# A change to a kernel

A Trainium2 kernel in raw Bass. Each change is traced through the code before it is run; then its result is given, and at the end why.

## The inputs

From the reference program:

~~~python
D_MODEL = 1024
BATCH = 1
SEQ = 256
DEPTH = 2
N_HEADS = 16
N_KV_GROUPS = 2
HEADS_PER_GROUP = N_HEADS // N_KV_GROUPS
HEAD_DIM = 64
N_KV_PARTS = 6
N_BRANCH = 3
L_CMP = 32
STRIDE_CMP = 16
L_SLC = 64
N_SEL = 16
WINDOW = 512
Q_CHUNK = 64
CONV_WIDTH = 31
FFN_HIDDEN = -(-(8 * D_MODEL) // (3 * 256)) * 256
EPS = 1e-6
NEG = -1e30
FORCE = 1e9
DEPTH_2 = 1
N_MEM = 256
D_MIX = D_MODEL
ML_HEADS = 4
ML_DH = D_MIX // 2 // ML_HEADS
ML_W = ML_HEADS * ML_DH
ML_CHUNK = 64
CONV_W = 4
FX_HEADS = 8
FX_DH = (D_MIX - ML_W) // FX_HEADS
FX_W = FX_HEADS * FX_DH
Q_BLOCK = 128
X_HEADS = 4
X_DH = D_MODEL // X_HEADS
D_FF = 4 * D_MODEL
IN_SIZES = (2 * ML_W, ML_W, ML_W, ML_HEADS, ML_HEADS, FX_W, FX_W, FX_W, FX_HEADS)
IN_COLS = 4 * ML_W + 2 * ML_HEADS + 3 * FX_W + FX_HEADS
_drawn_inputs = setup_inputs
def setup_inputs(seed=0):
    out = dict(first_inputs(seed))
    for name, value in second_inputs(seed + 1).items():
        if name != "x":
            out[name + "_2"] = value
    return out
def setup_inputs(seed=0):
    import zlib
    import numpy as np
    out = dict(_drawn_inputs(seed))
    spreads = {}
    factors = {'a_ln_b': 3.12,
     'cmp_pos_k': 8.0,
     'b_norm': 4.921,
     'ml_conv_b_2': 8.0,
     'ml_b_i_2': 64.0,
     'ml_b_f_2': 34.936,
     'fx_b_f_2': 26.168,
     'ln_x_2': 5.077,
     'ln_mem_2': 3.583}
    for name, (base, spread) in spreads.items():
        noise = np.random.default_rng([zlib.crc32(name.encode()), seed]).standard_normal(out[name].shape)
        drawn = base * np.exp(spread * noise) if base else spread * noise
        out[name] = __import__('jax').numpy.asarray(drawn.astype(out[name].dtype))
    for name, factor in factors.items():
        out[name] = (out[name] * factor).astype(out[name].dtype)
    return out
~~~

## The kernel

This version passes the check below. Parts that the changes do not touch are left out, as marked.

~~~python
from contextlib import ExitStack
import concourse.bass as bass
from concourse import mybir
F32 = mybir.dt.float32
F32R = mybir.dt.float32r
ACT = mybir.ActivationFunctionType
ALU = mybir.AluOpType
AX = mybir.AxisListType
P = 128
S, D = 256, 1024
TT = S // P
KT = D // P
# ... lines 13 to 18 left out
HEADS, GROUPS, DH = 16, 2, 64
NCMP = 15
MLH, MLD = 4, 128
FXH = 8
XH = 4
D_FF = 4 * D
# ... lines 25 to 31 stand in the diff
        ("ml_conv_b_2", 8), ("ln_x_2", 8), ("ln_mem_2", 8), ("ln2_2", 8)]
CONV, FFN0, NSA, FFN1, MID, IN2, MEM, CROSS, FF, LAST = range(10)
def build_kernel(nc, a, out):
# ... lines 35 to 40 left out
    with ctx:
# ... lines 42 to 45 left out
        def sem(name):
            return ctx.enter_context(nc.semaphore(name))
# ... lines 48 to 51 left out
        xn = halves("xn", [P, KT, S])
        ffa = halves("ffa", [P, 4, S])
        act = sb("act", [P, 7184])
        actf = act[:, :]
# ... lines 56 to 59 left out
        qT = sb("qT", [P, KT, S])
        qTf = qT[:, :, :].rearrange("p a b -> p (a b)")
# ... lines 62 to 76 left out
        soft = sb("soft", [P, 3, 800])
# ... lines 78 to 99 left out
        bank = [ctx.enter_context(nc.psum_tensor(f"bank{i}", [P, 512], F32)) for i in range(8)]
# ... lines 101 to 104 left out
        rows_r = softf[:, 2048:2048 + S]
# ... lines 106 to 109 left out
        pw2_row = qT[0:1, 0:4, :].rearrange("p a b -> p (a b)")
        QUAD, NQ = 32, P // 32
        ROUNDS, SPAN = 8, S + 28
        CONV_DVE = [0, 1]
        CONV_PE = [2, 3, 4, 5, 6, 7]
        RING = 3
        u_rows = nc.dram_tensor("u_rows", (KT, P, PAD + S), F32, kind="Internal").ap()
        quad_u = actf[:, 0:RING * NQ * SPAN].rearrange("p (r a x) -> p r a x", a=NQ, x=SPAN)
        at = RING * NQ * SPAN
        quad_w = actf[:, at:at + RING * NQ * ROUNDS * QUAD].rearrange("p (r a j c) -> p r a j c", a=NQ, j=ROUNDS, c=QUAD)
        quad_taps = ptf[:, 512:512 + NQ * KT * ROUNDS].rearrange("p (a f j) -> p a f j", a=NQ, f=KT)
        quad_one = ptf[:, 768:768 + QUAD]
        window = ptf[:, 0:2 * 32 * 2 * NCMP].rearrange("p (b l g n) -> p b l g n", b=2, l=32, g=GROUPS)
        BIAS = 416
        biases = actf[:, 0:HEADS * BIAS].rearrange("p (h c) -> p h c", c=BIAS)
        k2 = vf[:, 0:1024].rearrange("p (g b k) -> p g b k", g=GROUPS, b=2)
        vtok = vf[:, 1024:1536].rearrange("p (t b c) -> p t b c", t=TT, b=2)
        memk = actf[:, 0:2048].rearrange("p (f m) -> p f m", m=S)
        memv = actf[:, 2048:4096].rearrange("p (t c) -> p t c", t=TT)
        MLV = MLD + 1
        mlv = actf[:, 4096:4096 + TT * MLH * MLV].rearrange("p (t h c) -> p t h c", t=TT, c=MLV)
        mlo = actf[:, 5136:6160].rearrange("p (t c) -> p t c", t=TT)
        fxv = actf[:, 6160:7184].rearrange("p (t c) -> p t c", t=TT)
        row = scaled[0:FXH, :, :].rearrange("p a b -> p (a b)").rearrange("p (r t) -> p r t", t=S)
        memraw = actf[:, 0:2048].rearrange("p (t n) -> p t n", t=TT)
        uf = u[:, :, :].rearrange("p a b -> p (a b)")
# ... lines 136 to 142 stand in the diff
        cmp_hid = u[0:DH, 5:7, PAD:PAD + S].rearrange("p g (e j o n) -> p g e j o n", e=2, j=4, o=2)
        cmp_hid_g = u[0:DH, 5:7, PAD:PAD + S].rearrange("p g (e c) -> p g e c", e=2)
        cmp_k = u[:, 7, PAD:PAD + 2 * 2 * 16].rearrange("p (g e n) -> p g e n", g=GROUPS, e=2)
# ... lines 146 to 210 left out
        cmp_shifted = sem("cmp_shifted")
        cmp_exp = sem("cmp_exp")
        cmp_weighed = sem("cmp_weighed")
        kv_dve = sem("kv_dve")
        kv_act = sem("kv_act")
# ... lines 216 to 221 stand in the diff
        exp_done = sem("exp_done")
        dve_link = sem("dve_link")
# ... lines 224 to 231 left out
        o_ready = sem("o_ready")
# ... lines 233 to 254 left out
        chunks, chunk_of, freed, is_split, used_cols = [], {}, [], [], []
        def chunk(stage, parts, by=None, to_split=True, cols=SLOT):
# ... lines 257 to 265 left out
        def wide(stage, w, start, width, by=None):
# ... lines 267 to 301 left out
        wide("gates", a["b_w_in"][0], D, 48, (q_done, 1))
        for c in range(4):
            wide("q", a["b_w_in"][0], 256 * c, 256, (q_done, c + 2))
        residual("b_out", a["b_w_out"][0], 8)
# ... lines 306 to 323 left out
        for c in range(4):
            wide("xq", a["w_xq_2"][0], 256 * c, 256, (q_done, 5 + c + 1))
# ... lines 326 to 337 left out
        def splitter(emit):
            at = [0]
            def through(c):
                while at[0] <= min(c, len(chunks) - 1):
                    if is_split[at[0]]:
                        emit(at[0], nth[at[0]])
                    at[0] += 1
            return through
        stage_before = {FFN0: "pw2", NSA: "ffn0_out", FFN1: "b_out", MID: "ffn1_out", CROSS: "out2",
# ... lines 347 to 349 left out
        turning = [CONV, FFN0, NSA, FFN1, IN2, MEM, CROSS, FF]
        gains = {CONV: [("a_norm", 0)], FFN0: [("ffn_norm", 0)], NSA: [("kv_norm", 0), ("b_norm", 0)],
                 FFN1: [("ffn_norm", 8)], IN2: [("ln1_2", 0)], MEM: [("ln_mem_2", 0)],
# ... lines 353 to 357 left out
        h_order = [FFN0, NSA, FFN1, MID, IN2, CROSS, FF, LAST]
        residuals = [FFN0, NSA, FFN1, MID, CROSS, FF, LAST]
# ... lines 360 to 371 left out
        diag_order = [CONV, FFN0, NSA, FFN1, IN2, MEM]
        r_order = [FFN0, NSA, FFN1, IN2]
        added = {FFN0: FFN0, NSA: NSA, FFN1: FFN1, IN2: MID, CROSS: CROSS, FF: FF}
# ... lines 375 to 430 left out
        def _(pool):
# ... lines 432 to 484 left out
            for k in (NSA, FFN1, MID, IN2):
# ... lines 486 to 498 left out
        def _(sc):
# ... lines 500 to 509 left out
            def square(k, src, t, ready):
                sc.wait_ge(*ready)
# ... lines 512 to 529 left out
            def take_hi(k, which=0, ns=range(4)):
                name, off = gains[k][which]
                for n in ns:
                    if which == 0:
                        sc.wait_ge(turned, 4 * turning.index(k) + n + 1)
                    for kt in (2 * n, 2 * n + 1):
                        g = col[name] + off + kt
                        x = nc.scalar.activation(xn[0][:, kt, :], bank[n][:, S * (kt % 2):S * (kt % 2) + S], ACT.Copy,
# ... lines 538 to 558 left out
            for ft in range(KT):
# ... lines 560 to 563 left out
                nc.scalar.activation(softf[:, S * (ft % 4):S * (ft % 4) + S], bank[ft % 4][:, S:2 * S], ACT.Sigmoid,
                                     bias=vecT[:, col["a_pw1_b"] + 8 + ft:col["a_pw1_b"] + 9 + ft]
# ... lines 566 to 577 left out
            for n, ft in enumerate(CONV_PE):
                sc.wait_ge(quad_done, n + 1)
                nc.scalar.activation(v[:, ft, :], bank[4 + n % 4][:, 0:S], ACT.Identity,
                                     bias=vecT[:, col["a_dw_b"] + ft:col["a_dw_b"] + ft + 1]
                                     ).then_inc(conv_out, 1)
            for j in range(2):
                sc.wait_ge(centred, j + 1)
                nc.scalar.activation(actf[:, D * j:D * j + D], vf[:, D * j:D * j + D],
                                     ACT.Square).then_inc(squared, 1)
            sc.wait_ge(stat_done, 2)
            nc.scalar.activation(softf[:, 0:S], bank[1][:, 0:S], ACT.Sqrt, bias=eps_col[:, :]).then_inc(std_ready, 1)
            for ft in range(KT):
                sc.wait_ge(normed, ft // 2 + 1)
                nc.scalar.activation(v[:, ft, :], v[:, ft, :], ACT.Silu,
                                     bias=vecT[:, col["a_ln_b"] + ft:col["a_ln_b"] + ft + 1],
                                     scale=vecT[:, col["a_ln_g"] + ft:col["a_ln_g"] + ft + 1]
                                     ).then_inc(silu_ready, 1)
            def ffn_act(which):
                stage = f"ffn{which}"
                def hidden_hi(ft):
# ... lines 598 to 601 left out
                    nc.scalar.activation(ffa[0][:, ft % 4, :], ptf[:, b], ACT.Copy).then_inc(ffa_hi, 1)
# ... lines 603 to 615 left out
            def nsa_exp(i):
                s = scores_of(i)
                sc.wait_ge(shifted, i + 1)
                for n, piece in enumerate(NSA_PIECES):
                    x = nc.scalar.activation(s[:, piece], s[:, piece], ACT.Exp, scale=-1.0,
                                             bias=nmax[:, i % 2, n:n + 1], accum_out=rsum[:, i % 2, n:n + 1])
                x.then_inc(exp_done, 1)
            def cmp_exps(g):
                sc.wait_ge(cmp_shifted, g + 1)
                part = cmp_s[:, :, P * g:P * g + P]
                nc.scalar.activation(part, part, ACT.Exp, scale=DH ** -0.5).then_inc(cmp_exp, 1)
# ... lines 627 to 633 left out
            for g in range(GROUPS):
                for e in range(2):
                    at = (2 + g) * NCMP
                    x = nc.scalar.activation(cmp_hid[:, g, e, :, e, 0:NCMP], bank[7][0:DH, at:at + NCMP].unsqueeze(1)
                                             .broadcast_to([DH, 4, NCMP]), ACT.Silu)
            x.then_inc(kv_act, 1)
            sc.wait_ge(q_done, 1)
            for t in range(TT):
# ... lines 642 to 652 stand in the diff
                        d = slice(DH * e, DH * e + DH)
                        nc.scalar.activation(cmp_k[d, :, e, 0:NCMP], bank[7][d, 64:64 + GROUPS * NCMP]
                                             .rearrange("p (g n) -> p g n", g=GROUPS), ACT.Copy)
                    nc.scalar.activation(cmp_v[:, :, :], bank[7][:, S:2 * S].rearrange("p (g c) -> p g c", g=GROUPS),
                                         ACT.Copy).then_inc(kv_act, 1)
            def nsa_evac(i):
# ... lines 659 to 662 left out
                if i in CMP_TURN:
                    nc.scalar.activation(cmp_t[:, CMP_TURN.index(i), P:S], bank[5][:, 384:512], ACT.Copy)
                nc.scalar.activation(dst[:, 384:768], bank[5][:, 0:384], ACT.Copy).then_inc(pt_act, 1)
# ... lines 666 to 672 stand in the diff
                    if i + 2 < HEADS:
# ... lines 674 to 681 stand in the diff
            mem_src = a["mem_2"][0].rearrange("(t p) n -> p t n", p=P)
            sc.dma_start(memraw, mem_src).then_inc(mem_loaded, 16)
            sc.dma_start(gain_row[:, :], a["final_norm"].rearrange("(a n) -> a n", a=1)
                         .broadcast_to([P, D])).then_inc(gains_loaded, 16)
            boundary(FFN1)
            diagonals_of(FFN1)
# ... lines 688 to 728 left out
            def mlstm_exp(i):
                sc.wait_ge(ml_shift, i + 1)
                w = soft[:, i % 2, :]
                nc.scalar.activation(w[:, 0:S], w[:, 0:S], ACT.Exp, bias=rcol[:, 0, i:i + 1])
                nc.scalar.activation(w[:, S:3 * P], w[:, S:3 * P], ACT.Exp,
                                     bias=rcol[:, 1, i:i + 1]).then_inc(ml_exp, 1)
# ... lines 735 to 743 left out
            def fx_exp(i):
                n, s = HEADS + i, soft[:, i % 3, :]
                sc.wait_ge(shifted, n + 1)
                nc.scalar.activation(s[:, 0:P], s[:, 0:P], ACT.Exp, scale=-1.0, bias=nmax[:, i % 2, 0:1],
                                     accum_out=rsum[:, i % 2, 0:1])
                nc.scalar.activation(s[:, P:3 * P], s[:, P:3 * P], ACT.Exp, scale=-1.0,
                                     bias=nmax[:, i % 2, 1:2],
# ... lines 751 to 762 left out
            for i in range(FXH):
# ... lines 764 to 766 left out
                if i % 2 == 0 and i:
                    out_hi(HEADS + i, ffa[0][:, i // 2 - 1, :], bank[1 + 2 * ((i // 2 - 1) % 2)][:, 0:S])
# ... lines 769 to 771 left out
            out_hi(HEADS + FXH, ffa[0][:, 3, :], bank[3][:, 0:S])
            for t in range(TT):
                sc.wait_ge(ml_turned, t + 1)
                nc.scalar.activation(xn[0][:, 0:MLH, tok(t)], bank[4 + t][:, :].rearrange("p (h c) -> p h c", h=MLH),
                                     ACT.Copy).then_inc(o_hi, 1)
            boundary(CROSS)
            def x_exp(i):
                n = HEADS + FXH + i
                sc.wait_ge(shifted, n + 1)
                for t in range(TT):
                    x = nc.scalar.activation(soft[:, i % 2, S * t:S * t + S], bank[4 + i % 2][:, S * t:S * t + S],
                                             ACT.Exp, scale=rx[:, t:t + 1], bias=nmax[:, i % 2, 2 + t:3 + t],
                                             accum_out=rsum[:, i % 2, t:t + 1])
                x.then_inc(exp_done, 1)
            for b in range(4):
# ... lines 787 to 790 left out
                sc.wait_ge(q_done, 6 + b)
# ... lines 792 to 796 left out
                x.then_inc(q_ready, 1)
# ... lines 798 to 803 left out
            def x_out_hi(i):
                out_hi(HEADS + FXH + i + 1, xn[0][:, 2 * i:2 * i + 2, :].rearrange("p f t -> p (f t)"), bank[i][:, :])
# ... lines 806 to 813 left out
            for g in range(D_FF // S):
# ... lines 815 to 826 left out
                nc.scalar.activation(ffa[0][:, 2 * (g % 2):2 * (g % 2) + 2, :].rearrange("p f t -> p (f t)"),
# ... lines 828 to 832 left out
        def _(ve):
# ... lines 834 to 838 left out
            def less_hi(dst, src, hi):
                return nc.vector.tensor_tensor(dst, src, hi.bitcast(F32), ALU.subtract)
            def split(c, m):
                ve.wait_ge(split_hi, m + 1)
                n, (hi, lo) = used_cols[c], split_slot[m % SPLITS]
                less_hi(lo[:, 0:n], raw[c % RAWS][:, 0:n], hi[:, 0:n]).then_inc(split_lo, 1)
            through = splitter(split)
            def take(k, which=0, ns=range(4)):
                name, off = gains[k][which]
                for n in ns:
                    ve.wait_ge(xn_hi, xn_before[k] + 4 * which + n + 1)
                    for kt in (2 * n, 2 * n + 1):
                        g = col[name] + off + kt
                        x = nc.vector.scalar_tensor_tensor(
                            out=xn[1][:, kt, :], in0=bank[n][:, S * (kt % 2):S * (kt % 2) + S],
# ... lines 854 to 886 left out
            def copy_rows(k):
                ve.wait_ge(r_turned, r_order.index(k) + 1)
                link(nc.vector.tensor_copy(rows_r, bank[7][:, 0:S]))
            def by_rows_r(dst, src, f):
                return nc.vector.tensor_tensor(dst, src, rows_r.unsqueeze(1).broadcast_to([P, f, S]), ALU.mult)
# ... lines 892 to 969 left out
            for j in range(2):
                ve.wait_ge(squared, j + 1)
                x = nc.vector.tensor_tensor(actf[:, D * j:D * j + 512], actf[:, D * j:D * j + 512],
                                            actf[:, D * j + 512:D * j + D], ALU.add)
# ... lines 974 to 977 left out
            link(nc.vector.tensor_tensor(actf[:, 0:512], actf[:, 0:512], actf[:, D:D + 512], ALU.add))
            nc.vector.tensor_tensor(actf[:, 0:S], actf[:, 0:S], actf[:, S:2 * S], ALU.add).then_inc(squares_summed, 1)
# ... lines 980 to 985 left out
            def silu_halves(g):
                ve.wait_ge(silu_ready, 2 * g + 2)
                part = (slice(None), slice(2 * g, 2 * g + 2))
                nc.vector.tensor_copy(xn[0][part], v[part]).then_inc(silu_hi, 1)
                ve.wait_ge(silu_hi, g + 1)
                less_hi(xn[1][part], v[part], xn[0][part]).then_inc(silu_lo, 1)
# ... lines 992 to 997 left out
            def glu(which):
                stage = f"ffn{which}"
                def hidden(ft):
# ... lines 1001 to 1005 left out
                    less_hi(ffa[1][:, ft % 4, :], ptf[:, b], ffa[0][:, ft % 4, :]).then_inc(ffa_ready, 1)
                for ft in range(FT):
                    through(chunk_of[stage + "_in"][ft] + 2)
                    if ft == 0:
                        copy_rows((FFN0, FFN1)[which])
                    ve.wait_ge(up_done, UP0[stage] + ft + 1)
                    nc.vector.tensor_tensor(softf[:, S * (ft % 4):S * (ft % 4) + S], bank[ft % 4][:, 0:S], rows_r,
# ... lines 1013 to 1022 left out
            for b in range(2):
                x = nc.vector.tensor_tensor(kvs[:, b, :], bank[(4, 7)[b]][:, S * b:S * b + S], rows_r, ALU.mult)
            link(x)
            for b in range(2):
                kv = kvs[:, b, :].rearrange("p (n l) -> p l n", l=16)
                for part in range(2):
                    ls = slice(16 * part, 16 * part + 16)
                    for g in range(GROUPS):
                        half = slice(DH * g, DH * g + DH)
                        nc.vector.tensor_tensor(window[half, b, ls, g, :], kv[half, :, part:part + NCMP],
                                                posT[half, b, ls].unsqueeze(2).broadcast_to([DH, 16, NCMP]),
                                                ALU.add).then_inc(window_ready, 1)
            ve.wait_ge(kv_done, 3)
            take(NSA, 1)
            through(chunk_of["q"][0])
            for half in range(2):
                for g in range(GROUPS):
                    part = slice(DH * g, DH * g + DH)
                    nc.vector.tensor_tensor(k2[DH * half:DH * half + DH, g, :, :],
                                            bank[5][part, :].rearrange("p (b k) -> p b k", b=2),
                                            rows_r[part, :].unsqueeze(1).broadcast_to([DH, 2, S]),
                                            ALU.mult).then_inc(kv_dve, 1)
            through(chunk_of["q"][1])
            for t in range(TT):
                nc.vector.tensor_scalar(vtok[:, t, :, :].rearrange("p b c -> p (b c)"), bank[6][:, S * t:S * t + S],
                                        rstd[:, TT * NSA + t:TT * NSA + t + 1], None, ALU.mult).then_inc(kv_dve, 1)
            def q_scaled(b):
                ve.wait_ge(q_done, b + 2)
                by_rows_r(qT[:, 2 * b:2 * b + 2, :], bank[Q_BANK[b]][:, :].rearrange("p (f t) -> p f t", f=2),
                          2).then_inc(q_ready, 1)
            through(chunk_of["q"][2])
            ve.wait_ge(gates_done, 1)
            ve.wait_ge(consts_built, 9)
            link(nc.vector.tensor_scalar(gates[:, 0, 0:HEADS], gates[:, 0, 0:HEADS], valid[:, 0:1], None, ALU.mult))
            gate_of = gates[:, :, :].rearrange("p t (b h) -> p t b h", b=3)
# ... lines 1058 to 1065 stand in the diff
                if i >= 4:
                    ve.wait_ge(p_turned, i - 3)
                for n, piece in enumerate(NSA_PIECES):
                    t, branch = n // 2, n % 2
                    if t == 0:
                        src, bias = bank[i % 2][:, piece], biases[:, i, 0:P]
                    else:
                        src, bias = bank[2 + i % 2][:, S * branch:S * branch + S], biases[:, i, P:3 * P]
                    x = nc.vector.tensor_tensor_reduce(out=scores_of(i)[:, piece], in0=src, in1=bias,
                                                       scale=-DH ** -0.5, scalar=3e38, op0=ALU.add, op1=ALU.min,
                                                       accum_out=nmax[:, i % 2, n:n + 1])
                x.then_inc(shifted, 1)
# ... lines 1078 to 1091 left out
            def nsa_evac(i):
# ... lines 1093 to 1095 left out
                dst = weights_of(i)
                if i in CMP_TURN:
                    nc.vector.tensor_copy(cmp_t[:, CMP_TURN.index(i), 0:P], bank[4][:, 384:512])
                nc.vector.tensor_copy(dst[:, 0:384], bank[4][:, 0:384]).then_inc(pt_dve, 1)
            def nsa_out(ft):
                ve.wait_ge(o_hi, ft + 1)
                less_hi(xn[1][:, ft, :], bank[6 + ft % 2][:, 0:S], xn[0][:, ft, :]).then_inc(o_ready, 1)
            def nsa_normed(i):
                nsa_inverse(i)
                nsa_coef(i)
                nsa_weigh(i)
            def cmp_shift(g):
# ... lines 1108 to 1114 stand in the diff
                top = cmp_stat[:, g, 0:16].rearrange("p (t h) -> p t h", t=TT)
                link(nc.vector.tensor_reduce(top, s, AX.X, ALU.max))
                nc.vector.tensor_tensor(s, s, top.unsqueeze(3).broadcast_to([P, TT, 8, 16]),
                                        ALU.subtract).then_inc(cmp_shifted, 1)
            def cmp_weigh(g):
                ve.wait_ge(cmp_exp, g + 1)
                s = cmp_s[:, :, P * g:P * g + P].rearrange("p t (h n) -> p t h n", n=16)
                total = cmp_stat[:, g, 16:32].rearrange("p (t h) -> p t h", t=TT)
                share = cmp_stat[:, 2 + g, 0:16].rearrange("p (t h) -> p t h", t=TT)
                link(nc.vector.tensor_reduce(total, s, AX.X, ALU.add))
                link(nc.vector.reciprocal(share, total))
# ... lines 1126 to 1146 stand in the diff
                if p:
# ... lines 1148 to 1153 stand in the diff
            glu(1)
            boundary(IN2, of=FFN1)
            ve.wait_ge(gains_loaded, 32)
# ... lines 1157 to 1164 left out
            for group in range(2):
                for b in (2 * group, 2 * group + 1):
                    through(chunk_of["ml_qk"][b] + 2)
                    ve.wait_ge(in2_done, b + 1)
                    if b == 0:
                        nc.vector.tensor_tensor(u[:, 0, PAD:PAD + S], bank[0][:, 0:S], rows_r, ALU.mult)
                        x = nc.vector.tensor_tensor(u[:, 1, PAD:PAD + S], bank[7][:, S:2 * S], rows_r, ALU.mult)
# ... lines 1172 to 1200 left out
            for b in range(4):
                through(chunk_of["fx_q"][0] + b + 2)
                ve.wait_ge(in2_done, 7 + b)
                by_rows_r(qT[:, 2 * b:2 * b + 2, :], bank[b][:, :].rearrange("p (f t) -> p f t", f=2),
# ... lines 1205 to 1308 left out
            def fx_out(j):
                ve.wait_ge(o_hi, HEADS // 2 + j + 1)
                less_hi(ffa[1][:, j, :], bank[1 + 2 * (j % 2)][:, 0:S], ffa[0][:, j, :]).then_inc(o_ready, 1)
# ... lines 1312 to 1334 left out
            for t in range(TT):
                ve.wait_ge(o_hi, HEADS // 2 + FXH // 2 + t + 1)
                less_hi(xn[1][:, 0:MLH, tok(t)], bank[4 + t][:, :].rearrange("p (h c) -> p h c", h=MLH),
                        xn[0][:, 0:MLH, tok(t)]).then_inc(ml_ready, 1)
# ... lines 1339 to 1349 left out
            def x_out(i):
                ve.wait_ge(o_hi, HEADS // 2 + FXH // 2 + TT + i + 1)
                less_hi(xn[1][:, 2 * i:2 * i + 2, :].rearrange("p f t -> p (f t)"), bank[i][:, :],
                        xn[0][:, 2 * i:2 * i + 2, :].rearrange("p f t -> p (f t)")).then_inc(o_ready, 1)
# ... lines 1354 to 1370 left out
            for g in range(D_FF // S):
# ... lines 1372 to 1374 left out
                if g == 0:
                    for j in range(2):
                        at = slice(S * j, S * j + S)
                        x = nc.vector.scalar_tensor_tensor(out=ptf[:, at], in0=bank[(0, 7)[j]][:, at], scalar=0.0,
                                                           in1=softf[:, at], op0=ALU.max, op1=ALU.mult)
# ... lines 1380 to 1386 left out
                less_hi(ffa[1][f].rearrange("p f t -> p (f t)"), ptf[:, b],
                        ffa[0][f].rearrange("p f t -> p (f t)")).then_inc(ffa_ready, 1)
# ... lines 1389 to 1398 left out
        def _(te):
            mm = nc.tensor.matmul
            turn_of = [0]
            def weights(stage, n, k, unsplit=False):
                c = chunk_of[stage][n]
                assert c == turn_of[0]
                turn_of[0] += 1
                if not is_split[c]:
                    te.wait_ge(raw_loaded[c % RAWS], loads_through(c))
                    return c, raw[c % RAWS]
                te.wait_ge(*lo_count(c))
                return c, [kn(s, used_cols[c] // k, k) for s in split_slot[nth[c] % SPLITS]]
            def used(c, x):
                x.then_inc(freed[c][0], 1)
            def mm3(dst, left, right, start, stop):
                mm(dst, left[0], right[0], start=start, stop=False)
                mm(dst, left[0], right[1], start=False, stop=False)
                return mm(dst, left[1], right[0], start=False, stop=stop)
# ... lines 1417 to 1419 left out
            def turn(k, src=h):
                idx = turning.index(k)
                for t in range(TT):
                    te.wait_ge(root_diag_ready, TT * diag_order.index(k) + t + 1)
                    for kt in range(KT):
                        x = mm(bank[kt // 2][:, S * (kt % 2) + P * t:S * (kt % 2) + P * t + P],
                               src[:, t, P * kt:P * kt + P], root_diag[:, t, :], start=True, stop=True)
                        if t == TT - 1 and kt % 2:
                            x.then_inc(turned, 1)
            def turn_half(k, half):
                for t in range(TT):
                    te.wait_ge(h_ready, h_part(added[k], t, half))
                    for kt in range(4 * half, 4 * half + 4):
                        x = nc.tensor.transpose(bank[kt // 2][:, S * (kt % 2) + P * t:S * (kt % 2) + P * t + P],
                                                h[:, t, P * kt:P * kt + P], ident[:, :])
                        if t == TT - 1 and kt % 2:
# ... lines 1436 to 1441 left out
            def first_pair(k, stage, b):
                c, w = weights(stage, 0, KT)
                for half in range(2):
                    for j in range(2):
                        for kt in range(4 * half, 4 * half + 4):
                            if j == 0 and kt % 2 == 0:
                                te.wait_ge(xn_ready, xn_before[k] + kt // 2 + 1)
                            x = mm3(bank[(b, 7)[j]][:, S * j:S * j + S], part(w, ALL, kt, slice(P * j, P * j + P)),
                                    part(xn, ALL, kt, ALL), kt == 0, kt == KT - 1)
                        if half == j == 0:
                            turn_half(k, 1)
                used(c, x)
            def features(dst, w, c0, ready=None):
                for kt in range(KT):
                    if ready is not None and kt % 2 == 0:
                        te.wait_ge(xn_ready, ready + kt // 2 + 1)
                    x = mm3(dst, part(w, ALL, kt, slice(c0, c0 + P)), part(xn, ALL, kt, ALL),
                            kt == 0, kt == KT - 1)
                return x
            def tokens(dst, w, cols, t, k0=0, k1=KT, first=True, ready=None, left=None):
                for kt in range(k0, k1):
                    if ready:
                        te.wait_ge(*ready(kt))
                    x = mm3(dst, part(left, ALL, kt - k0, tok(t)) if left else part(xn, ALL, kt, tok(t)),
                            part(w, ALL, kt - k0, cols),
                            kt == 0 and first, kt == KT - 1)
                return x
            def feature_pair(stage, n, b, before=None, ready=None):
                c, w = weights(stage, n, KT)
                if before:
                    te.wait_ge(*before)
                for j in range(2):
                    x = features(bank[b][:, S * j:S * j + S], w, P * j, ready if j == 0 else None)
                used(c, x)
            def by_token(stage, n, b0, b1, each=None):
                for half in range(2):
                    c, w = weights(stage, n + half, 4)
                    for t, b in enumerate((b0, b1)):
                        x = tokens(bank[b][:, :], w, ALL, t, 4 * half, 4 * half + 4)
                        if half and each:
                            x.then_inc(each, 1)
                    if not (half and each):
                        used(c, x)
            def residual_product(stage, following, bias=False, ready=None, free=None, heads_in=None):
                for col_half in range(2):
                    for half in range(2):
                        c, w = weights(stage, 2 * col_half + half, 4)
                        for t in range(TT):
                            dst = bank[4 + 2 * t + col_half][:, :]
                            if t and free and col_half == half == 0:
                                te.wait_ge(*free)
                            if bias and half == 0:
                                mm(dst, ones[0:1, :], pw2_row[0:1, 512 * col_half:512 * col_half + 512],
                                   start=True, stop=False)
                            x = tokens(dst, w, ALL, t, 4 * half, 4 * half + 4, first=not bias,
                                       ready=ready if col_half == 0 and t == 0 else None,
                                       left=heads_in if half else None)
                            if half:
                                x.then_inc(acc_done, 1)
                        if half == 0:
                            used(c, x)
                            if col_half:
                                turn_half(following, 0)
            def down(stage, g, count, ready, following):
                c, w = weights(stage, g, 2)
                te.wait_ge(ffa_ready, ready)
                for t, half in ends(added.get(following, LAST)):
                    if following and 2 * g + 2 == count and t == half == 1:
                        turn_half(following, 0)
                    for q in range(2):
                        kt = 2 * g + q
                        x = mm3(bank[4 + 2 * t + half][:, :], part(ffa, ALL, kt % 4, tok(t)),
                                part(w, ALL, q, slice(512 * half, 512 * half + 512)),
                                kt == 0, kt == count - 1)
                    if kt == count - 1:
                        x.then_inc(acc_done, 1)
                if 2 * g + 2 < count:
                    used(c, x)
# ... lines 1520 to 1580 left out
            mm(bank[1][:, 0:S], mean_w[:, :], actf[:, 0:S], start=True, stop=True).then_inc(stat_done, 1)
            te.wait_ge(small_loaded, 16 * 6)
            residual_product("pw2", FFN0, bias=True, ready=lambda kt: (silu_lo, kt // 2 + 1))
            def ffn(k, which, following):
                stage = f"ffn{which}"
                first_pair(k, stage + "_in", 0)
                for g in range(FC + 1):
# ... lines 1588 to 1594 left out
                    if g:
                        down(stage + "_out", g - 1, FT, FT * which + 2 * g, following)
# ... lines 1597 to 1600 left out
            c, w = weights("kv", 2, KT)
            for t in range(TT):
                x = tokens(bank[6][:, S * t:S * t + S], w, ALL, t)
            used(c, x)
            te.wait_ge(window_ready, 8)
            for b in range(2):
                c, w = weights("phi", b, 1)
# ... lines 1608 to 1610 left out
                           window[:, b, l, :, :].rearrange("p g n -> p (g n)"), start=l == 0, stop=l == 31)
                used(c, x)
            lanes = [slice(0, DH), slice(DH, P)]
# ... lines 1614 to 1619 stand in the diff
                for e in range(2):
# ... lines 1621 to 1630 stand in the diff
            te.wait_ge(xn_ready, xn_before[NSA] + 8)
            c, w = weights("gates", 0, KT)
# ... lines 1633 to 1646 stand in the diff
                    te.wait_ge(kv_act, 1)
                    te.wait_ge(kv_dve, 4)
# ... lines 1649 to 1652 left out
                    for g in range(GROUPS):
                        for e in range(2):
                            at = S + P * g + DH * e
                            x = mm(bank[7][:, at:at + DH], cmp_hid_g[:, g, e, :], phi2[:, 1, :],
                                   start=True, stop=True)
                    x.then_inc(phi_done, 1)
            def nsa_turn(i):
# ... lines 1660 to 1665 left out
                if i in CMP_TURN:
                    g = CMP_TURN.index(i)
# ... lines 1668 to 1670 left out
                for b, at, src in turns:
                    x = nc.tensor.transpose(bank[b][:, at:at + P], s[:, src:src + P], ident[:, :])
                x.then_inc(p_turned, 1)
            def nsa_pv(p):
                te.wait_ge(pt_dve, 2 * p + 2)
# ... lines 1676 to 1683 stand in the diff
                w = [weights_of(2 * p + e) for e in range(2)]
                for b in range(2):
                    for e in range(2):
                        mm(dst[e], vtok[:, 0, b, d], w[e][:, 384 * b:384 * b + S], start=b == 0, stop=False)
                    for e in range(2):
                        mm(dst[e][:, P:S], vtok[:, 1, b, d], w[e][:, 384 * b + S:384 * b + 384],
# ... lines 1690 to 1701 stand in the diff
            nsa_pv(HEADS // 2 - 1)
            residual_product("b_out", FFN1, ready=lambda kt: (o_ready, kt + 1), free=(o_ready, HEADS // 2 - 1))
            ffn(FFN1, 1, IN2)
            first_pair(IN2, "ml_qk", 0)
            for b in range(1, 4):
                feature_pair("ml_qk", b, b)
                if b == 2:
# ... lines 1709 to 1717 left out
            c, w = weights("rows", 0, KT)
            for t in range(TT):
                x = tokens(bank[6][:, 16 * t:16 * t + 16], w, ALL, t)
            used(c, x)
# ... lines 1722 to 1728 left out
            for b in range(3):
                feature_pair("xkv_k", b, XKV_BANK[b], ready=xn_before[MEM] if b == 0 else None)
# ... lines 1731 to 1763 left out
            def memory_values(n):
                half, t = n // 2 % 2, n % 2
# ... lines 1766 to 1769 left out
                if t == 0:
                    now[:] = weights("xkv_v", n // 2, 4)
                c, w = now
                x = tokens(bank[4 + t][:, :], w, ALL, t, 4 * half, 4 * half + 4)
                if half:
                    x.then_inc(xkv_done, 1)
                elif t:
                    used(c, x)
            now = [None, None]
            def fx_score(i):
# ... lines 1780 to 1786 left out
                for t, cols, keys in ((0, slice(0, P), slice(0, P)), (1, slice(P, 3 * P), slice(0, S))):
                    mm(s[:, cols], qT[e, j, tok(t)], qT[e, 4 + j, keys], start=True, stop=False)
# ... lines 1789 to 1803 left out
            def fx_pv(i):
                n, j = HEADS + i, i // 2
                te.wait_ge(pt_act, n + 1)
                if i % 2 == 0 and j >= 2:
                    te.wait_ge(o_ready, HEADS // 2 + j - 1)
# ... lines 1809 to 1828 left out
            residual_product("out2", CROSS, ready=lambda kt: (ml_ready, TT) if kt < MLH else (o_ready, HEADS // 2 + kt - 3),
                             heads_in=ffa)
            def x_score(i):
                if i >= 2:
                    te.wait_ge(exp_done, HEADS + FXH + i - 1)
                for t in range(TT):
                    for k in range(2):
                        x = mm(bank[4 + i % 2][:, S * t:S * t + S], qT[:, 2 * i + k, tok(t)],
                               memk[:, 2 * i + k, :], start=k == 0, stop=k == 1)
# ... lines 1838 to 1844 stand in the diff
                    feature_pair("xq", b, b)
                else:
# ... lines 1847 to 1857 left out
            def x_pv(i):
                te.wait_ge(pt_act, HEADS + FXH + i + 1)
                for half in range(2):
                    at = S * i + P * half
                    for k in range(2):
# ... lines 1863 to 1869 stand in the diff
                x_turn(i)
                if i:
                    x_pv(i - 1)
            x_pv(XH - 1)
            residual_product("xo", FF, ready=lambda kt: (o_ready, HEADS // 2 + FXH // 2 + kt // 2 + 1))
# ... lines 1875 to 1898 left out
~~~

## The check

Each version is built for the chip and then run in the instruction-level simulator with its race detector on. The run must end, and the outputs must be finite and agree with the reference within bounds. A version can fail by a data race, a semaphore race, a deadlock, NaN or inf, wrong values, a read of memory that it has not written, or a refusal by the build. The simulator fills memory that was never written with NaN and refuses most reads of bytes that still belong to an earlier tile.

## Change 1, to the kernel above

~~~diff
--- before.py
+++ after.py
@@ -25,7 +25,7 @@
 RAWS, SPLITS = 4, 3
 SLOT = 2048
 XSCALE = (D // XH) ** -0.5
-Q_BANK = [0, 1, 4, 5]
+Q_BANK = [5, 4]
 XKV_BANK = [0, 1, 2, 6, 4, 5, 4, 5]
 VECS = [("a_norm", 8), ("a_pw1_b", 16), ("a_dw_b", 8), ("a_ln_g", 8), ("a_ln_b", 8),
         ("kv_norm", 8), ("b_norm", 8), ("ffn_norm", 16), ("final_norm", 8), ("ln1_2", 8),
@@ -136,7 +136,7 @@
         num = uf[:, 1024:1024 + TT * MLH * MLV].rearrange("p (i c) -> p i c", c=MLV)
         mlsq = uf[:, 0:TT * MLH * MLD].rearrange("p (i c) -> p i c", c=MLD)
         NSA_PIECES = [slice(0, 128), slice(128, 256), slice(288, 544), slice(544, 800)]
-        CMP_TURN = [1, 5]
+        CMP_TURN = [1, 9]
         cmp_t = u[:, 0:2, PAD:PAD + S]
         cmp_v = u[:, 2, PAD:PAD + S].rearrange("p (g c) -> p g c", g=GROUPS)
         cmp_s = u[:, 3:5, PAD:PAD + S]
@@ -216,6 +216,7 @@
         phi_done = sem("phi_done")
         q_done = sem("q_done")
         q_ready = sem("q_ready")
+        q_part = sem("q_part")
         gates_done = sem("gates_done")
         score_done = sem("score_done")
         shifted = sem("shifted")
@@ -642,11 +643,8 @@
                 x = nc.scalar.activation(gates[:, t, :], bank[4][:, 48 * t:48 * t + 48], ACT.Sigmoid,
                                          scale=rstd[:, TT * NSA + t:TT * NSA + t + 1])
             x.then_inc(gates_done, 1)
-            for b in range(4):
-                through(min(chunk_of["q"][b] + 2, chunk_of["q"][3] + 1))
-                if b == 3:
-                    nsa_exp(0)
-                    cmp_exps(0)
+            for b in range(2):
+                through(chunk_of["q"][b] + 2)
                 if b == 0:
                     sc.wait_ge(phi_done, 3)
                     for e in range(2):
@@ -666,7 +664,9 @@
             def out_hi(pv, dst, src):
                 sc.wait_ge(pv_done, pv)
                 nc.scalar.activation(dst, src, ACT.Copy).then_inc(o_hi, 1)
+            nsa_exp(0)
             nsa_exp(1)
+            cmp_exps(0)
             for p in range(HEADS // 2):
                 for i in (2 * p, 2 * p + 1):
                     nsa_evac(i)
@@ -674,8 +674,12 @@
                         nsa_exp(i + 2)
                     if i % 2 == 0 and p:
                         out_hi(2 * p, xn[0][:, p - 1, :], bank[6 + (p - 1) % 2][:, 0:S])
-                    if i == 1:
+                    if i == 5:
+                        through(chunk_of["b_out"][0])
+                    if i == 7:
                         cmp_exps(1)
+                    if i == 11:
+                        through(chunk_of["b_out"][1])
             out_hi(HEADS, xn[0][:, HEADS // 2 - 1, :], bank[7][:, 0:S])
             through(chunk_of["b_out"][2])
             sc.wait_ge(shifted, HEADS)
@@ -1058,8 +1062,6 @@
             q_scaled(0)
             through(chunk_of["q"][3])
             q_scaled(1)
-            through(chunk_of["q"][3] + 1)
-            q_scaled(2)
             def nsa_shift(i):
                 ve.wait_ge(score_done, i + 1)
                 ve.wait_ge(bias_built, i + 1)
@@ -1108,7 +1110,7 @@
                 ve.wait_ge(cmp_score, g + 1)
                 ve.wait_ge(bias_built, 8 * g + 8)
                 s = cmp_s[:, :, P * g:P * g + P].rearrange("p t (h n) -> p t h n", n=16)
-                x = nc.vector.tensor_tensor(s, bank[6 + g][:, 0:S].rearrange("p (t h n) -> p t h n", t=TT, n=16),
+                x = nc.vector.tensor_tensor(s, bank[6 + g][:, S * g:S * g + S].rearrange("p (t h n) -> p t h n", t=TT, n=16),
                                             biases[:, 8 * g:8 * g + 8, 3 * P:3 * P + 32]
                                             .rearrange("p h (t n) -> p t h n", t=TT), ALU.add)
                 link(x)
@@ -1126,21 +1128,28 @@
                 link(nc.vector.tensor_tensor(share, share, gate_of[:, :, 0, 8 * g:8 * g + 8], ALU.mult))
                 nc.vector.tensor_tensor(s, s, share.unsqueeze(3).broadcast_to([P, TT, 8, 16]),
                                         ALU.mult).then_inc(cmp_weighed, 1)
+            def part_scaled(n):
+                ve.wait_ge(*((q_done, 4 + n // 2) if n % 2 else (q_part, 1 + n // 2)))
+                nc.vector.tensor_tensor(qT[:, 4 + n, :], bank[6 + (n + 1) % 2][:, S:2 * S], rows_r,
+                                        ALU.mult).then_inc(q_ready, 1)
             nsa_shift(0)
+            nsa_shift(1)
+            part_scaled(0)
+            nsa_normed(0)
             cmp_shift(0)
-            q_scaled(3)
-            nsa_shift(1)
-            nsa_normed(0)
-            cmp_weigh(0)
             for p in range(HEADS // 2):
                 if 2 * p + 2 < HEADS:
                     nsa_shift(2 * p + 2)
                 if p == 0:
-                    cmp_shift(1)
+                    cmp_weigh(0)
                 nsa_evac(2 * p)
-                if p == 1:
+                if p == 4:
                     cmp_weigh(1)
                 nsa_normed(2 * p + 1)
+                if p < 3:
+                    part_scaled(p + 1)
+                if p == 3:
+                    cmp_shift(1)
                 if 2 * p + 3 < HEADS:
                     nsa_shift(2 * p + 3)
                 nsa_evac(2 * p + 1)
@@ -1148,6 +1157,10 @@
                     nsa_out(p - 1)
                 if 2 * p + 2 < HEADS:
                     nsa_normed(2 * p + 2)
+                if p == 3:
+                    through(chunk_of["b_out"][0])
+                if p == 6:
+                    through(chunk_of["b_out"][1])
             nsa_out(HEADS // 2 - 1)
             through(chunk_of["b_out"][2])
             boundary(FFN1)
@@ -1614,6 +1627,8 @@
             def nsa_score(p):
                 if p:
                     te.wait_ge(shifted, 2 * p)
+                if p >= 4:
+                    te.wait_ge(q_ready, p - 1)
                 g = p // (HEADS // GROUPS // 2)
                 for e in range(2):
                     mm(bank[e][:, 0:2 * P], qT[lanes[e], p, 0:P], k2[lanes[e], g, :, 0:P], start=True, stop=True)
@@ -1621,10 +1636,10 @@
                     mm(bank[2 + e][:, :], qT[lanes[e], p, P:S], k2[lanes[e], g, :, :].rearrange("p b k -> p (b k)"),
                        start=True, stop=True).then_inc(score_done, 1)
             def cmp_scores(g):
-                te.wait_ge(q_ready, 2 * g + 2)
+                te.wait_ge(q_ready, 4 * g + 2)
                 for p in range(4 * g, 4 * g + 4):
                     for t in range(TT):
-                        at = P * t + 32 * (p % 4)
+                        at = S * g + P * t + 32 * (p % 4)
                         x = mm(bank[6 + g][:, at:at + 32], qT[:, p, tok(t)],
                                cmp_k[:, g, :, :].rearrange("p e n -> p (e n)"), start=True, stop=True)
                 x.then_inc(cmp_score, 1)
@@ -1633,14 +1648,19 @@
             for t in range(TT):
                 x = tokens(bank[4][:, 48 * t:48 * t + 48], w, ALL, t)
             used(c, x)
-            for b in range(4):
-                if b == 3:
-                    te.wait_ge(q_ready, 2)
-                    te.wait_ge(kv_act, 2)
-                    te.wait_ge(kv_dve, 6)
-                    nsa_score(0)
-                    cmp_scores(0)
-                if b == 2:
+            def q_features(n):
+                if n % 2 == 0:
+                    at_q[:] = weights("q", 2 + n // 2, KT)
+                c, w = at_q
+                x = features(bank[6 + (n + 1) % 2][:, S:2 * S], w, P * (n % 2))
+                if n % 2:
+                    used(c, x)
+                else:
+                    x.then_inc(q_part, 1)
+            at_q = [None, None]
+            te.wait_ge(kv_dve, 4)
+            for b in range(2):
+                if b == 1:
                     te.wait_ge(gates_done, 1)
                 feature_pair("q", b, Q_BANK[b])
                 if b == 0:
@@ -1676,8 +1696,10 @@
                 te.wait_ge(pt_act, 2 * p + 2)
                 if p >= 2:
                     te.wait_ge(o_ready, p - 1)
-                else:
-                    te.wait_ge(cmp_shifted, p + 1)
+                if p < 3:
+                    te.wait_ge(q_ready, p + 4)
+                if p == 3:
+                    te.wait_ge(cmp_shifted, 2)
                 g = p // (HEADS // GROUPS // 2)
                 d = slice(DH * g, DH * g + DH)
                 dst = [bank[6 + p % 2][lanes[e], 0:S] for e in range(2)]
@@ -1690,12 +1712,27 @@
                            start=False, stop=False)
                 j = slice(32 * (p % 4), 32 * (p % 4) + 32)
                 mm(bank[6 + p % 2][:, 0:S], cmp_v[j, g, :], cmp_t[j, g, :], start=False, stop=True).then_inc(pv_done, 2)
-            cmp_scores(1)
+            te.wait_ge(q_ready, 1)
+            te.wait_ge(kv_dve, 6)
+            nsa_score(0)
+            te.wait_ge(kv_act, 2)
+            q_features(0)
             nsa_score(1)
+            cmp_scores(0)
             for p in range(HEADS // 2):
                 nsa_turn(2 * p)
                 if p:
                     nsa_pv(p - 1)
+                if p == 0:
+                    te.wait_ge(cmp_shifted, 1)
+                elif p == 1:
+                    te.wait_ge(q_ready, 3)
+                elif p < 4:
+                    te.wait_ge(o_ready, p - 1)
+                if p < 3:
+                    q_features(p + 1)
+                if p == 3:
+                    cmp_scores(1)
                 nsa_turn(2 * p + 1)
                 if p + 2 < HEADS // 2:
                     nsa_score(p + 2)
@@ -1838,7 +1875,7 @@
                 x.then_inc(score_done, 1)
             for b in range(4):
                 if b == 3:
-                    te.wait_ge(q_ready, 6)
+                    te.wait_ge(q_ready, 8)
                     x_score(0)
                     x_score(1)
                 if b:
@@ -1863,7 +1900,7 @@
                         x = mm(bank[i][:, S * half:S * half + S], memv[:, k, at:at + P],
                                pt[:, i % 2, S * k:S * k + S], start=k == 0, stop=k == 1)
                 x.then_inc(pv_done, 1)
-            te.wait_ge(q_ready, 8)
+            te.wait_ge(q_ready, 10)
             for i in range(XH):
                 if i + 2 < XH:
                     x_score(i + 2)
~~~

### Trace

1. The diff, hunk by hunk.
- `Q_BANK` becomes `[5, 4]`: q pairs 0 and 1 land in banks 5 and 4.
- `CMP_TURN = [1, 9]`: the second compressed-score transpose moves from head 5 to head 9.
- A new semaphore `q_part` is added.
- ScalarE: the q loop shrinks to two trips. `nsa_exp(0)` and `cmp_exps(0)` move, `cmp_exps(1)` goes to i==7, and the b_out splits go to i==5 and i==11.
- VectorE: `q_scaled(2)` and `q_scaled(3)` are removed. `part_scaled(n)` reads bank 7 or 6, columns 256:512, and writes `qT[:, 4+n, :]`. `cmp_shift(1)` and `cmp_weigh(1)` move to p==3 and p==4, with two new `through` calls.
- `cmp_shift` and `cmp_scores` use columns `S * g` onward.
- TensorE: `q_features(n)` runs inside the head-pair loop, with new waits there and in `nsa_score` and `nsa_pv`.
- The later `q_ready` constants go 6→8 and 8→10.

2. Counts. `q_ready` is 1 and 2 from `q_scaled`, then 3, 4, 5, 6 from parts 0 to 3. `nsa_score(4..7)` waits 3..6, which matches qT rows 4..7. `cmp_scores(0)` waits 2 and `cmp_scores(1)` waits 6. The cross-attention part starts from 6 instead of 4, so 8 and 10 keep the old offsets. `q_done` is 1 for gates and 2..5 for the q chunks; part 1 waits 4 and part 3 waits 5. `q_part` is 1 and 2 for parts 0 and 2. All agree.

3. Banks 5 and 4. Bank 5 is read by the k2 products. `te.wait_ge(kv_dve, 4)` stands before the q loop and covers all four. Bank 4 is read by the gate sigmoids, and `gates_done` is awaited at b==1. Before `nsa_turn(0)` writes banks 4 and 5, `cmp_scores(0)` has waited for `q_ready` 2, so both `q_scaled` reads are over.

4. Bank 7, part 0. It writes columns 256:512, where cmp_v was read; `te.wait_ge(kv_act, 2)` closes that. Bank 6, part 1: `cmp_shift(0)` read columns 0:256, and `te.wait_ge(cmp_shifted, 1)` at p==0 orders it. Part 2 (bank 7) waits `q_ready` 3. Part 3 (bank 6) waits `o_ready` 1, so `out_hi` and `nsa_out(0)` are finished with bank 6.

5. `nsa_pv` on the same banks. pv(0) waits `q_ready` 4 (part 1, bank 6), pv(1) waits 5 (part 2, bank 7), and pv(2) waits 6 (part 3, bank 6). `cmp_scores(1)` at p==3 writes bank 7 after `o_ready` 2. pv(3) waits `cmp_shifted` 2. Same-bank collisions, which the Trainium skill's PSUM page describes as errors even at different columns, do not arise here.

6. Does the order lock up?
- VectorE at p=0 does shift(2), cmp_weigh(0), evac(0), normed(1), part_scaled(1), shift(3). Part 1 needs `q_features(1)`, which TensorE issues after `nsa_turn(0)`.
- At p=1, part_scaled(2) needs `q_features(2)`. That comes after pv(0), whose evacuations 0 and 1 are already done.
- At p=2, part_scaled(3) needs `o_ready` 1 from `nsa_out(0)` at p=1.
- At p=3, cmp_shift(1) needs `cmp_scores(1)`, which needs `o_ready` 2 from p=2.
- ScalarE reaches `cmp_exps(1)` at i==7, after shift(9), which follows cmp_shift(1).
- b_out[0] and b_out[1] reuse the split slots of q1 and q2, both released by then. The slot wait itself is in lines left out.
No cycle is visible.

7. Head 9 transpose. cmp_weigh(1) stands at p==4, before turn(9). evac(9) copies cmp_t before its `pt_dve` and `pt_act` increments. pv(4), the first user of g=1, waits for 10 of each. It closes.

8. The moved matmuls also read an SBUF operand. `features` issues `mm3(dst, part(w, ...), part(xn, ALL, kt, ALL), ...)` for kt 0..7, so each `q_features` reads all of xn[0] and xn[1]. Who writes xn during the head loop? ScalarE writes it with `out_hi(2 * p, xn[0][:, p - 1, :], ...)` at even i with p≥1. VectorE writes it in `nsa_out(p - 1)`, into `xn[1][:, ft, :]`. In the old code all four q products stood before the first `nsa_turn`, so xn was dead by then. Now parts 2 and 3 run at p=1 and p=2.

9. Part 2 by hand. TensorE at p=1 runs nsa_turn(2), nsa_pv(0) (whose last matmul adds 2 to `pv_done`), `te.wait_ge(q_ready, 3)` (already met by pv(0)'s wait for 4), and then `q_features(2)`. ScalarE at i=2 runs evac(2) (after turn(2)), exp(4) (after shift(4), which VectorE does at the start of its p=1), and then `out_hi(2, xn[0][:, 0, :], bank[6][:, 0:S])`. The only wait in `out_hi` is `sc.wait_ge(pv_done, pv)` with 2. Nothing in that chain follows `q_features(2)`, which reads xn[0][:, 0, :]. The write and the reads are therefore unordered. `nsa_out(0)` is ordered, since part_scaled(2) precedes it on VectorE and waits for `q_part` 2; ScalarE has no such wait.

10. Part 3 by hand. TensorE at p=2 waits `o_ready` 1. That means both xn[0][:, 0, :] and xn[1][:, 0, :] already hold the attention output of head pair 0. `q_features(3)` then contracts those rows as if they were normalised input, so qT row 7 (heads 14 and 15) is finite but wrong on every schedule. It also races with `out_hi(4)`, which writes xn[0][:, 1, :] after pv(1), just before `q_features(3)`.

11. Could xn be a different buffer on one side? `xn = halves("xn", [P, KT, S])` is the only printed definition, and the b_out product reads `part(xn, ALL, kt, tok(t))` as its heads. Both uses are the same memory.

12. Weighing. Counts, banks and the wait graph hold. The failure is the lifetime of xn. Two unordered accesses, the ScalarE write from `out_hi` against the TensorE reads of `q_features(2)`, are met first at p=1 and exist on every schedule. The wrong contraction of part 3 comes later and would surface only in the comparison. The forecast is a race report on xn[0], with wrong values as the runner-up.

Verdict before the run: it fails with a data race (chance of passing: 3 in 100).

### Result

The version failed with a data race.

~~~text
RaceCondition: Single-core race (core 0)
READ(soft) without proper synchronization with prior op WRITE(soft) which is Activation instruction #208, but this READ is only synchronized with Activation instructions through #204.
Prior Instruction I-1089 : ACT Activation out=[dt.float32@soft_set+1888:[[2400, 128], [1, 256]], dt.float32@rsum_set+2:[[12, 128], [1, 1]]] in=[dt.float32@soft_set+1888:[[2400, 128], [1, 256]], dt.float32@nmax_set+2:[[12, 128], [1, 1]], -1, 0] func=ActivationFunctionType.Exp 
Current Instruction I-2579 : DVE TensorTensor wait:S[q_done]>=4 out=[dt.float32@qT_set+1280:[[2048, 128], [1, 256]]] in=[dt.float32@bank6_set+256:[[512, 128], [1, 256]], dt.float32@soft_set+2048:[[2400, 128], [1, 256]]] op=AluOpType.mult  update:S[q_ready]++1
~~~

## Trying a fix

The message says VectorE I-2579, which waits `q_done` 4 and writes `qT` row 5, so `part_scaled(1)`, reads softf 2048:2304 unordered against ScalarE I-1089, an Exp on softf 1888:2144. The read is `rows_r`; the write is piece 288:544 of soft row 2, hence `nsa_exp(2)`. `nsa_shift(2)` has already overwritten these scales. `if p < 3:` with `part_scaled(p + 1)` set it off; parts 2 and 3 slip alike. Steps 8 to 10 show the same slip in `xn`: `q_features(2)` and `q_features(3)` outlive its input. A repair must finish all scalings before `nsa_shift(2)` and all products before `nsa_pv(0)`. Ordering them inside trip 0 of the head loop serves both lifetimes and needs no memory whose other users are unprinted.

~~~diff
--- before.py
+++ after.py
@@ -1139,14 +1139,17 @@
             cmp_shift(0)
             for p in range(HEADS // 2):
-                if 2 * p + 2 < HEADS:
+                if p and 2 * p + 2 < HEADS:
                     nsa_shift(2 * p + 2)
                 if p == 0:
                     cmp_weigh(0)
                 nsa_evac(2 * p)
+                if p == 0:
+                    for n in range(1, 4):
+                        part_scaled(n)
                 if p == 4:
                     cmp_weigh(1)
                 nsa_normed(2 * p + 1)
-                if p < 3:
-                    part_scaled(p + 1)
+                if p == 0:
+                    nsa_shift(2)
                 if p == 3:
                     cmp_shift(1)
@@ -1697,6 +1700,6 @@
                 if p >= 2:
                     te.wait_ge(o_ready, p - 1)
-                if p < 3:
-                    te.wait_ge(q_ready, p + 4)
+                if p == 0:
+                    te.wait_ge(q_ready, 6)
                 if p == 3:
                     te.wait_ge(cmp_shifted, 2)
@@ -1726,11 +1729,9 @@
                 if p == 0:
                     te.wait_ge(cmp_shifted, 1)
-                elif p == 1:
-                    te.wait_ge(q_ready, 3)
-                elif p < 4:
-                    te.wait_ge(o_ready, p - 1)
-                if p < 3:
-                    q_features(p + 1)
+                    for n in range(1, 4):
+                        te.wait_ge(q_ready, n + 1)
+                        q_features(n)
                 if p == 3:
+                    te.wait_ge(o_ready, 2)
                     cmp_scores(1)
                 nsa_turn(2 * p + 1)
~~~

`nsa_shift(2)` now follows every use of `rows_r`, and `nsa_pv(0)` follows every q product, so `out_hi(2)` cannot overwrite `xn` early. Waits 2, 3 and 4 guard banks 6 and 7 between parts; wait 6 guards the first value product. The new risk is a deadlock: the parts need only `nsa_turn(0)`, whose printed needs come before them, but some of its waits are left out. Another fault of the change may also still be hidden. Chance of passing: 80 in 100.

The patched version passed the check.

The run confirms that the two reorderings together pass the check, though not on a chip; no hunk ran alone. They cure both lifetimes, giving up the spread of parts 2 and 3 over trips 1 and 2. "must finish" holds only without separate storage for the rows and the head outputs, the other place to mend; and for `xn` the bound is the write in `out_hi(2)`, not `nsa_pv(0)`, which only comes before it. Wait 2 guards nothing new: `cmp_scores(0)` has already waited for it, and `cmp_shifted` 1 guards bank 6 for part 1, so only waits 3 and 4 guard a bank between parts. The parts also need more than `nsa_turn(0)`: on TensorE they stand behind the wait for `cmp_shifted` 1, and on VectorE behind `cmp_weigh(0)`, both met by work before the head loop. "every use of `rows_r`" means the q stage: `copy_rows` refills it for `glu(1)`.

## Why change 1 failed

The deciding rule comes from the code: `rows_r` and row 2 of `soft` share bytes, so the scales live only until the first score there. Before the change, `q_scaled(3)` stood ahead of `nsa_shift(1)`, which protected every use in the q stage. A chip would be harmed too: `nsa_shift(2)` overwrites all 256 columns first in VectorE's own order, so parts 1 to 3 would not scale by the rows.

The trace in hindsight. The outcome was reached by a wrong cause: step 12 says "The failure is the lifetime of xn" and forecasts a race report on `xn[0]`. The reported pair is in `soft` and is met earlier, in the p=0 trip. Step 6 wrote down the fatal order, "shift(2), cmp_weigh(0), evac(0), normed(1), part_scaled(1)", but tested it only for a lock-up. No step asked where `rows_r` lives.

Steps 8 to 10 recount correctly and name a second fault in the code, which no run reported because the check stopped earlier. The patched version does not have it: all four q products precede `nsa_pv(0)`, which `out_hi(2)` awaits. Step 6 left the split-slot wait to unseen lines. The pass of the patched version supports the `q_ready`, `q_done` and `q_part` counts; it does not test step 6's order of the parts, which the patch replaced.

To carry over. When reads are moved later into a loop, check every operand of the moved instruction, scale rows included, against all that the loop may write before the read, under its own name as with `xn` or through another view as with `rows_r`, which lies in the third slot of `soft`.
